# A change to a kernel

A Trainium2 kernel in raw Bass. Each change is traced through the code before it is run; then its result is given, and at the end why.

## The inputs

From the reference program:

~~~python
D_MODEL = 1024
BATCH = 1
SEQ = 1024
DEPTH = 1
CHUNK = 64
Q_BLOCK = 128
HEAD_DIM = 64
DA_HEADS = 4
DA_VDIM = 2 * HEAD_DIM
DA_QK_WIDTH = DA_HEADS * 2 * HEAD_DIM
DA_WIDTH = DA_HEADS * DA_VDIM
SB_HEADS = 8
SB_WIDTH = SB_HEADS * HEAD_DIM
MIX_WIDTH = DA_WIDTH + SB_WIDTH
IN_WIDTH = 2 * DA_QK_WIDTH + DA_WIDTH + 3 * SB_WIDTH
ROPE_THETA = 500000.0
ROPE_DIM = HEAD_DIM // 4
PEER_HEADS = 8
PEER_QDIM = 256
PEER_HALF = PEER_QDIM // 2
N_KEYS = 128
N_EXPERTS = N_KEYS * N_KEYS
PEER_TOPK = 16
PEER_TOKEN_BLOCK = 128
EPS = 1e-6
kernel_name = "hybrid_diffattn_stickbreaking_peer"
_drawn_inputs = setup_inputs
def setup_inputs(seed: int = 0) -> dict:
    key = jax.random.key(seed)
    ks = jax.random.split(key, 12)
    f32 = jnp.float32
    nrm = lambda k, shp, sc: jax.random.normal(k, shp, f32) * sc
    return {
        "x": nrm(ks[0], (BATCH, SEQ, D_MODEL), 1.0),
        "norm1_g": 1.0 + nrm(ks[1], (DEPTH, D_MODEL), 0.02),
        "w_in": nrm(ks[2], (DEPTH, D_MODEL, IN_WIDTH), D_MODEL ** -0.5),
        "da_qk_norm_g": 1.0 + nrm(ks[3], (DEPTH, 2, HEAD_DIM), 0.02),
        "da_lambda": nrm(ks[4], (DEPTH, 4, HEAD_DIM), 0.1),
        "da_subln_g": 1.0 + nrm(ks[5], (DEPTH, DA_VDIM), 0.02),
        "w_out": nrm(ks[6], (DEPTH, MIX_WIDTH, D_MODEL), MIX_WIDTH ** -0.5),
        "norm2_g": 1.0 + nrm(ks[7], (DEPTH, D_MODEL), 0.02),
        "peer_wq": nrm(ks[8], (DEPTH, D_MODEL, PEER_HEADS * PEER_QDIM), D_MODEL ** -0.5),
        "peer_keys": nrm(ks[9], (DEPTH, PEER_HEADS, 2, N_KEYS, PEER_HALF), PEER_HALF ** -0.5),
        "peer_u": nrm(ks[10], (DEPTH, N_EXPERTS, D_MODEL), D_MODEL ** -0.5),
        "peer_v": nrm(ks[11], (DEPTH, N_EXPERTS, D_MODEL), PEER_HEADS ** -0.5),
    }
def setup_inputs(seed=0):
    import zlib
    import numpy as np
    out = dict(_drawn_inputs(seed))
    spreads = {}
    factors = {'da_lambda': 126.824, 'da_subln_g': 2.898, 'norm2_g': 4.259}
    for name, (base, spread) in spreads.items():
        noise = np.random.default_rng([zlib.crc32(name.encode()), seed]).standard_normal(out[name].shape)
        drawn = base * np.exp(spread * noise) if base else spread * noise
        out[name] = __import__('jax').numpy.asarray(drawn.astype(out[name].dtype))
    for name, factor in factors.items():
        out[name] = (out[name] * factor).astype(out[name].dtype)
    return out
~~~

## The kernel

This version passes the check below. Parts that the changes do not touch are left out, as marked.

~~~python
import concourse.bass as bass
from concourse import mybir
from contextlib import ExitStack
F = mybir.dt.float32
R = mybir.dt.float32r
U32 = mybir.dt.uint32
ACT = mybir.ActivationFunctionType
ALU = mybir.AluOpType
AX = mybir.AxisListType
P = 128
T = 1024
D = 1024
C = D // P
TB = T // P
HALF = 512
PEER_HEADS = 8
K = 16
NK = 128
PICKS = PEER_HEADS * K
GB = 2
# ... lines 21 to 23 left out
def project(nc, a_hi, a_lo, ident, cos_d, sin_d, x_d, norm_g_d, w_d, qk_g_d, qT_d, kT_d, v_d):
    G = 6
    ITEMS = 8
    HD = 64
    NH = HALF // HD
    ROT = HD // 4 // 2
    with ExitStack() as c:
        def sb(name, shape, dt=F):
            return c.enter_context(nc.sbuf_tensor(name, shape, dt))
        def sem(name):
            return c.enter_context(nc.semaphore(name))
# ... lines 35 to 87 left out
        def _(sp):
# ... lines 89 to 106 left out
            sp.dma_start(gain[:, :], norm_g_d.unsqueeze(0).to_broadcast([P, D])).then_inc(small_in, 16)
            sp.dma_start(qk_gain[:, :, :], qk_g_d.unsqueeze(0).to_broadcast([P, 2, HD])).then_inc(small_in, 16)
# ... lines 109 to 126 left out
        def _(pool):
            pool.memset(neg_half[:, :], -0.5).then_inc(const_ok, 1)
            pool.wait_ge(const_ok, 1)
            def split_low(g, part):
                s = slice(2 * part, 2 * part + 2)
                pool.wait_ge(w_hi_ok, 4 * g + part + 1)
                pool.tensor_tensor(w_lo[:, g % 2, s], w_raw[:, s], w_hi[:, g % 2, s].bitcast(F),
                                   ALU.subtract).then_inc(w_lo_ok, 1)
# ... lines 135 to 150 left out
        def _(act):
            def split_high(g, part):
# ... lines 153 to 156 left out
                act.activation(w_hi[:, g % 2, s], w_raw[:, s], ACT.Copy).then_inc(w_hi_ok, 1)
            def take_block(tb):
                act.wait_ge(tr_ok, tb + 1)
                act.activation(a_hi[:, :, tb * P:(tb + 1) * P], tr_ps[:, tb % 2], ACT.Copy).then_inc(hi_ok, 1)
# ... lines 161 to 176 left out
            for g in range(G):
                for k in range(ITEMS):
# ... lines 179 to 185 left out
                    else:
                        slot = out_slot(stored)
                        act.wait_ge(pr_ok, n + 1)
                        act.activation(slot, pr_ps[:, n % 4], ACT.Copy,
                                       scale=HD ** -0.5 if g == 3 else 1.0).then_inc(st_ok, 1)
# ... lines 191 to 193 left out
                if g in (1, 2):
                    for pair in range(4):
                        for half in range(2):
                            slot = out_slot(stored)
                            act.wait_ge(qt_ok, 4 * (g - 1) + pair + 1)
                            act.activation(slot, tr_ps[:, pair % 2, 4 * half:4 * half + 4],
                                           ACT.Copy).then_inc(st_ok, 1)
                            stored += 1
        @block.vector
        def _(dve):
            def low(tb):
                dve.wait_ge(hi_ok, tb + 1)
                s = slice(tb * P, (tb + 1) * P)
                dve.tensor_tensor(a_lo[:, :, s], tr_ps[:, tb % 2], a_hi[:, :, s].bitcast(F),
                                  ALU.subtract).then_inc(lo_ok, 1)
# ... lines 209 to 214 left out
            for tb in range(TB + 1):
                if tb < TB:
                    dve.wait_ge(rstd_ok, tb + 1)
                    dve.scalar_tensor_tensor(out=x[:, tb % 4], in0=x[:, tb % 4], scalar=rstd[:, tb:tb + 1],
                                             in1=gain[:, :], op0=ALU.mult, op1=ALU.mult).then_inc(xs_ok, 1)
# ... lines 220 to 224 left out
            for g in range(2):
# ... lines 226 to 231 left out
                dve.tensor_scalar(qk_ss[:, g], qk_ss[:, g], 1.0 / HD, EPS, ALU.mult, ALU.add).then_inc(qvar_ok, 1)
                dve.wait_ge(qrstd_ok, g + 1)
                flat = qk[:, g].rearrange("p b (h d) -> p (b h) d", d=HD)
                dve.tensor_tensor(flat, flat, qk_rstd[:, g].rearrange("p b h -> p (b h)").unsqueeze(2)
                                  .to_broadcast([P, TB * NH, HD]), ALU.mult).then_inc(scaled, 1)
                dve.wait_ge(scaled, g + 1)
                dve.tensor_tensor(flat, flat, qk_gain[:, g].unsqueeze(1).to_broadcast([P, TB * NH, HD]),
                                  ALU.mult).then_inc(gained, 1)
                dve.wait_ge(gained, g + 1)
                for part in range(2):
# ... lines 242 to 253 left out
                    dve.tensor_tensor(t[3], q1, si, ALU.mult).then_inc(rot_mul, 1)
# ... lines 255 to 258 left out
        def _(pe):
# ... lines 260 to 266 left out
            def item(g, k):
# ... lines 268 to 273 left out
                if g in (3, 4):
                    wide = slice((k % 2) * HALF, (k % 2) * HALF + HALF)
# ... lines 276 to 302 left out
def route(nc, a_hi, a_lo, x_first, ident, x_d, w_out_d, norm_g_d, wq_d, keysT_d, h_d, score_d):
# ... lines 304 to 306 left out
    with ExitStack() as c:
        def sb(name, shape, dt=F):
            return c.enter_context(nc.sbuf_tensor(name, shape, dt))
        def sem(name):
            return c.enter_context(nc.semaphore(name))
# ... lines 312 to 352 left out
        def _(sp):
# ... lines 354 to 366 left out
            sp.dma_start(gain[:, :], norm_g_d.unsqueeze(0).to_broadcast([P, D])).then_inc(small_in, 16)
# ... lines 368 to 387 left out
        def _(pool):
            pool.memset(neg_half[:, :], -0.5).then_inc(const_ok, 1)
            pool.wait_ge(const_ok, 1)
            def split_low(g):
                for part in range(4):
                    s = slice(2 * part, 2 * part + 2)
                    pool.wait_ge(w_hi_ok, g)
                    pool.tensor_tensor(w_lo[:, g % 2, s], w_raw[:, s], w_hi[:, g % 2, s].bitcast(F),
                                       ALU.subtract).then_inc(w_lo_ok, 1)
            for part in (0, 2):
                s = slice(2 * part, 2 * part + 2)
                pool.wait_ge(first_hi, part + 1)
                pool.tensor_tensor(w_lo[:, 0, s], w_raw[:, s], w_hi[:, 0, s].bitcast(F),
                                   ALU.subtract).then_inc(first_lo[part], 1)
# ... lines 402 to 411 left out
        def _(act):
            def split_high(g):
# ... lines 414 to 416 left out
                act.activation(w_hi[:, g % 2], w_raw[:, :, :], ACT.Copy).then_inc(w_hi_ok, 1)
# ... lines 418 to 423 left out
            def take_block(tb):
                act.wait_ge(tr_ok, tb + 1)
                act.activation(a_hi[:, :, tb * P:(tb + 1) * P], tr_ps[:, :, :], ACT.Copy).then_inc(hi_ok, 1)
            for part in range(4):
                s = slice(2 * part, 2 * part + 2)
                act.wait_ge(first_in[part], 16)
                act.activation(w_hi[:, 0, s], w_raw[:, s], ACT.Copy).then_inc(first_hi, 1)
# ... lines 431 to 438 left out
            for n in range(SCORED):
# ... lines 440 to 442 left out
                act.activation(qT[:, n % 2], pr_ps[:, n % 4], ACT.Copy).then_inc(q_ok, 1)
# ... lines 444 to 446 left out
        def _(dve):
# ... lines 448 to 456 left out
            def scale(tb):
                dve.wait_ge(rstd_ok, tb + 1)
                dve.scalar_tensor_tensor(out=x_first[:, tb] if tb < GB else xs[:, tb % 2], in0=h[:, tb],
                                         scalar=rstd[:, tb:tb + 1], in1=gain[:, :], op0=ALU.mult,
                                         op1=ALU.mult).then_inc(xs_ok, 1)
            def low(tb):
                dve.wait_ge(hi_ok, tb + 1)
                s = slice(tb * P, (tb + 1) * P)
                dve.tensor_tensor(a_lo[:, :, s], tr_ps[:, :, :], a_hi[:, :, s].bitcast(F),
                                  ALU.subtract).then_inc(lo_ok, 1)
            for part in (1, 3):
                s = slice(2 * part, 2 * part + 2)
                dve.wait_ge(first_hi, part + 1)
                dve.tensor_tensor(w_lo[:, 0, s], w_raw[:, s], w_hi[:, 0, s].bitcast(F),
                                  ALU.subtract).then_inc(first_lo[part], 1)
# ... lines 472 to 475 left out
            for tb in range(TB + 2):
                if tb < TB:
                    add(1, tb)
                if 1 <= tb <= TB:
                    mean(tb - 1)
                    scale(tb - 1)
# ... lines 482 to 489 left out
        def _(pe):
# ... lines 491 to 510 left out
            def query_item(n):
# ... lines 512 to 514 left out
                wide = slice((k % 2) * HALF, (k % 2) * HALF + HALF)
                cols = slice(k // 2 * P, k // 2 * P + P)
                passes = [(w[:, g % 2, ch, cols], a[:, ch, wide]) for ch in range(C)
# ... lines 518 to 546 left out
def hidden(nc, x_hi, x_lo, x_first, iota, iota16, ident, uT_d, u_d, score_d, hid_d, gate_d, pick_v, pick_act,
           blocks=TB):
    H = PEER_HEADS
    SLOTS = 16
    TOK = P // SLOTS
    BATCH = TOK // 2
    STAGE = 64
    PER = STAGE // TOK
# ... lines 555 to 557 left out
    W = TD // 2
    NO_GATES = GB * SLOTS
    LAG = (SLOTS // 2, SLOTS)
    with ExitStack() as c:
        def sb(name, shape, dt=F):
            return c.enter_context(nc.sbuf_tensor(name, shape, dt))
        def sem(name):
            return c.enter_context(nc.semaphore(name))
        u_raw = sb("u_raw", [P, C, P])
        u_hi = sb("u_hi", [P, 2, C, P], R)
# ... lines 568 to 577 stand in the diff
        top_ix = sb("top_ix", [P, H, 2, K], U32)
        top_ixf = sb("top_ixf", [P, H, 2, K])
        best = sb("best", [P, H, K])
        pick = sb("pick", [P, H, K], U32)
        pick_part = sb("pick_part", [P, 2, H, K], U32)
        pick_partf = top.rearrange("p h c k -> p c h k")
        expert = sb("expert", [P, 2, H, K])
        share = sb("share", [P, H, K])
# ... lines 586 to 594 stand in the diff
        found = sb("found", [P, GB, D])
        hid_ps = c.enter_context(nc.psum_tensor("hid_ps", [P, 2, 2, HALF], F))
        gate_ps = c.enter_context(nc.psum_tensor("gate_ps", [P, TOK, NK], F))
        turn_ps = c.enter_context(nc.psum_tensor("turn_ps", [P, 4, P], F))
        score_in = sem("score_in")
        u_in = sem("u_in")
        u_hi_ok = sem("u_hi_ok")
        u_lo_ok = sem("u_lo_ok")
# ... lines 603 to 611 stand in the diff
        ranked = sem("ranked")
        looked = sem("looked")
# ... lines 614 to 619 stand in the diff
        late_in = [sem("late_in0"), sem("late_in1")]
        late_dotted = [sem("late_dotted0"), sem("late_dotted1")]
        pick_gelu = sem("pick_gelu")
        block = c.enter_context(nc.Block())
        def late(g):
            return score[:, g * PEER_HEADS:(g + 1) * PEER_HEADS].rearrange("p h n -> p (h n)")
        def late_picks(s):
            return [(g, s * LAG[g] // SLOTS) for g in range(GB) if s * LAG[g] % SLOTS == 0]
        @block.sync
        def _(sp):
            def load_u(j):
                sp.dma_start(u_raw[:, :, :], uT_d[bass.ds(j, 1)].rearrange("o p c i -> p (o c) i"))\
                    .then_inc(u_in, 16)
            def load_scores(tb):
                sp.dma_start(score[:, :, :],
                             score_d[bass.ds(tb, 1)].rearrange("o t (h n) -> t (o h) n", n=NK))\
                    .then_inc(score_in, 16)
            def store_gates(tb, s, n):
                cols = slice(n * NK // PARTS, (n + 1) * NK // PARTS)
                sp.wait_ge(gate_ok, (tb - GB) * SLOTS + s + PER)
                sp.dma_start(gate_d[bass.ds(2 * (tb - GB) + s // PER, 1), :, cols].rearrange("o i j t -> i (o j) t"),
                             stage[:, s // PER, cols]).then_inc(stage_out[s // PER], 16)
            def body(tb, phase, ahead, last):
                for s in range(SLOTS):
                    j = tb * SLOTS + s
                    if not (last and s >= SLOTS - 2):
                        sp.wait_ge(u_lo_ok, j + 2)
                        load_u(j + 2)
                    if phase == 0 and s == 7:
                        sp.wait_ge(looked, LOOKS)
                        load_scores(1)
                    if phase == 1 and s == 0:
                        sp.wait_ge(looked, LOOKS * 2)
                        load_scores(2)
                    if s == 15 and ahead and phase:
                        sp.wait_ge(looked, LOOKS * (tb + 2))
                        load_scores(tb + 2)
                    sp.wait_ge(hid_ok, j + 1)
                    sp.dma_start(hid_d[bass.ds(j, 1)].rearrange("o i t -> i (o t)"),
                                 hid[:, s % 2]).then_inc(hid_out[s % 2], 16)
                    if s % PER < PARTS and s >= PER and phase >= GB:
                        store_gates(tb, 0, s % PER)
                    elif s < PARTS and phase > GB:
                        store_gates(tb - 1, PER, s)
# ... lines 664 to 667 left out
            for tb in range(GB + 1):
                body(tb, tb, True, False)
            with sp.Fori(GB + 1, blocks - 2) as tb:
                body(tb, GB + 1, True, False)
            body(blocks - 2, GB + 1, False, False)
            body(blocks - 1, GB + 1, False, True)
            for n in range(PARTS):
                store_gates(blocks - 1, PER, n)
            for s in range(2):
                sp.wait_ge(hid_out[s], 16 * blocks * SLOTS // 2)
                sp.wait_ge(stage_out[s], 16 * PARTS * (blocks - GB))
        @block.scalar
        def _(act):
            def exponents(tb):
                act.wait_ge(ranked, RANKS * tb + 10)
                act.activation(share[:, :, :], share[:, :, :], ACT.Exp).then_inc(exped, 1)
            def round_u(j, s, first):
                act.wait_ge(u_in, 16 * (j + 1))
# ... lines 686 to 701 stand in the diff
                    if not (last and s == SLOTS - 1):
                        round_u(j + 1, (s + 1) % 2, phase == 0 and s == 0)
                    if phase == 0 and s == 6:
# ... lines 705 to 712 stand in the diff
                    act.activation(hid[:, s % 2].rearrange("p (h n) -> p h n", h=2),
                                   hid_ps[:, s % 2, :, 0:W], ACT.Gelu).then_inc(hid_ok, 1)
                    if phase < GB:
                        continue
                    if phase > GB and s % PER == 0:
                        act.wait_ge(stage_out[s // PER], 16 * PARTS * (tb - GB))
                    act.wait_ge(gate_mm, j - NO_GATES + 1)
                    t0 = (s % PER) * TOK
                    act.activation(stage[:, s // PER, :, t0:t0 + TOK].rearrange("p j t -> p t j"),
                                   gate_ps[:, :, :], ACT.Copy).then_inc(gate_ok, 1)
            round_u(0, 0, True)
            for tb in range(GB + 1):
                body(tb, tb, False)
            with act.Fori(GB + 1, blocks - 1) as tb:
                body(tb, GB + 1, False)
            body(blocks - 1, GB + 1, True)
            for g in range(GB):
                act.wait_ge(dotted[g], PICKS - LAG[g])
                act.wait_ge(late_dotted[g], LAG[g])
            act.activation(pick_act[:, :, :], pick_act[:, :, :], ACT.Gelu).then_inc(pick_gelu, 1)
        @block.gpsimd
        def _(pool):
            def low_u(j, s):
# ... lines 736 to 741 stand in the diff
                    .then_inc(found_in[g], 16)
            def gather_late(g, n):
                if n:
                    pool.wait_ge(late_dotted[g], n)
                else:
                    pool.wait_ge(looked, LOOKS * blocks)
                k = PICKS - LAG[g] + n
# ... lines 749 to 778 stand in the diff
            with pool.Fori(GB + 1, blocks - 1) as tb:
                body(tb, GB + 1, False)
            body(blocks - 1, GB + 1, True)
# ... lines 782 to 802 stand in the diff
            def keys_first_values(tb):
                reached(score_in, 16 * (tb + 1))
                for h, half in streams:
                    last = dve.max(top[:, h, half, 0:8], score[:, 2 * h + half])
                last.then_inc(ranked, 1)
            def keys_first_indices(tb):
                reached(ranked, RANKS * tb + 1)
# ... lines 810 to 828 left out
            def pair_sums(tb):
                reached(ranked, RANKS * tb + 5)
                dve.tensor_copy(top_ixf[:, :, :, :], top_ix[:, :, :, :])
                dve.tensor_tensor(cand[:, :, :, :], top[:, :, 0].unsqueeze(3).to_broadcast([P, H, K, K]),
                                  top[:, :, 1].unsqueeze(2).to_broadcast([P, H, K, K]),
# ... lines 834 to 851 left out
            def pairs_second(tb):
# ... lines 853 to 855 left out
                last.then_inc(tables, 1)
                dve.wait_ge(tables, TABLES * tb + 1)
                dve.tensor_tensor(share[:, :, :], best[:, :, :],
                                  best[:, :, 0:1].to_broadcast([P, H, K]), ALU.subtract).then_inc(ranked, 1)
# ... lines 860 to 869 left out
            def sum_shares(tb):
                dve.wait_ge(exped, tb + 1)
                dve.tensor_reduce(total[:, 0], share[:, :, :], AX.X, ALU.add).then_inc(looked, 1)
                dve.wait_ge(looked, LOOKS * tb + 7)
                dve.reciprocal(total[:, 1], total[:, 0]).then_inc(tables, 1)
                dve.wait_ge(tables, TABLES * tb + 2)
                dve.tensor_tensor(share[:, :, :], share[:, :, :],
                                  total[:, 1].unsqueeze(2).to_broadcast([P, H, K]), ALU.mult).then_inc(looked, 1)
            def look_equal(tb, half):
# ... lines 879 to 882 left out
                dve.tensor_tensor(cand[:, :, :, :], pick_partf[:, half].unsqueeze(3).to_broadcast([P, H, K, K]),
                                  iota16[:, :].unsqueeze(1).unsqueeze(1).to_broadcast([P, H, K, K]),
                                  ALU.is_equal).then_inc(looked, 1)
            def look_times(tb, half):
                dve.wait_ge(looked, LOOKS * tb + 3 * half + 1)
                dve.tensor_tensor(cand[:, :, :, :], cand[:, :, :, :],
                                  top_ixf[:, :, half].unsqueeze(2).to_broadcast([P, H, K, K]),
                                  ALU.mult).then_inc(looked, 1)
# ... lines 891 to 909 stand in the diff
                if s == 1:
                    keys_first_indices(tb)
                if s == 2:
                    keys_take_out(tb)
                if s == 3:
                    keys_second_values(tb)
# ... lines 916 to 940 left out
                    sum_shares(tb)
            def flat(t):
                return t.rearrange("p h k -> p (h k)")
            def keep_picks(g):
                dve.wait_ge(looked, LOOKS * (g + 1))
                dve.scalar_tensor_tensor(out=pick_u[:, g], in0=flat(expert[:, 0]), scalar=float(NK),
# ... lines 947 to 957 stand in the diff
                                         op0=ALU.mult, op1=ALU.mult,
                                         accum_out=pick_act[:, g, bass.ds(n, 1)]).then_inc(dotted[g], 1)
                if not last:
                    dve.wait_ge(dotted[g], n + 1)
                    dve.tensor_copy(pick_now[:, g:g + 1], pick_u[:, g, bass.ds(n + 1, 1)]).then_inc(pick_ok[g], 1)
            def dot_late(g, n):
                k = PICKS - LAG[g] + n
                dve.wait_ge(late_in[g], 16 * (n + 1))
                dve.scalar_tensor_tensor(out=late(g), in0=late(g), scalar=1.0, in1=x_first[:, g],
                                         op0=ALU.mult, op1=ALU.mult,
                                         accum_out=pick_act[:, g, k:k + 1]).then_inc(late_dotted[g], 1)
            def body(tb, phase, last):
# ... lines 970 to 976 stand in the diff
                    else:
                        dot(0, j - 1 - LAG[0], False)
                        if phase > 1 or s:
                            dot(1, j - 1 - LAG[1], False)
                    if last and s:
                        for g, n in late_picks(s - 1):
                            dot_late(g, n)
                    if not last:
                        rank(tb + 1, s)
                if phase == 0:
                    keep_picks(1)
                elif not last:
                    read_tables(tb + 1, phase == 1)
            for s in range(SLOTS):
                rank(0, s)
            keep_picks(0)
            for tb in range(GB + 1):
                body(tb, tb, False)
            with dve.Fori(GB + 1, blocks - 1) as tb:
                body(tb, GB + 1, False)
            body(blocks - 1, GB + 1, True)
            for g in range(GB):
                dot(g, PICKS - LAG[g] - 1, True)
            for g, n in late_picks(SLOTS - 1):
                dot_late(g, n)
            dve.wait_ge(pick_gelu, 1)
            dve.tensor_tensor(pick_act[:, :, :], pick_act[:, :, :], pick_share[:, :, :], ALU.mult)
        @block.tensor
        def _(pe):
            def turn(tb):
                pe.wait_ge(looked, LOOKS * (tb + 1))
                for n, src in enumerate((expert[:, 0], expert[:, 1], share[:, :, :])):
                    last = pe.transpose(turn_ps[:, n], src.rearrange("p h k -> p (h k)"), ident[:, :])
                last.then_inc(turned, 1)
            def body(tb, phase, last):
                for s in range(SLOTS):
                    j = tb * SLOTS + s
                    pe.wait_ge(u_lo_ok, j + 1)
                    if not (phase == 0 and s < 2):
                        pe.wait_ge(hid_ok, j - 1)
                    n = 0
                    for ch in range(C):
                        for w, x in ((u_hi, x_hi), (u_hi, x_lo), (u_lo, x_hi)):
                            for half in range(2):
                                mm = pe.matmul(hid_ps[:, s % 2, half, 0:W], w[:, s % 2, ch],
                                               x[:, ch, GB * P + half * W:GB * P + (half + 1) * W],
                                               start=n == 0, stop=n == 3 * C - 1)
                            n += 1
                    mm.then_inc(hid_mm, 1)
                    if s == 15 and phase and not last:
                        turn(tb + 1)
                    if phase < GB:
# ... lines 1029 to 1041 stand in the diff
            with pe.Fori(GB + 1, blocks - 1) as tb:
                body(tb, GB + 1, False)
            body(blocks - 1, GB + 1, True)
def attend(nc, ident, mask_da_d, mask_sb_d, mix_hi, mix_lo, lam_d, sub_g_d, qT_d, kT_d, v_d):
    HEADS_A = 4
    HEADS_B = 8
    HD = 64
# ... lines 1049 to 1052 left out
    SCALE = HD ** -0.5
    LAMBDA_INIT = 0.8 - 0.6
    PER = 4
# ... lines 1056 to 1062 left out
    with ExitStack() as c:
        def sb(name, shape, dt=F):
            return c.enter_context(nc.sbuf_tensor(name, shape, dt))
        def sem(name):
            return c.enter_context(nc.semaphore(name))
        mask_raw = sb("mask_raw", [P, 2, P])
        mask = sb("mask", [P, 2, P], R)
        unit = sb("unit", [P, P], R)
# ... lines 1071 to 1093 left out
        s_ps = c.enter_context(nc.psum_tensor("s_ps", [P, 2, T], F))
        wT_ps = c.enter_context(nc.psum_tensor("wT_ps", [P, 2, PER, P], F))
        o_ps = c.enter_context(nc.psum_tensor("o_ps", [P, HALF], F))
        oT_ps = c.enter_context(nc.psum_tensor("oT_ps", [P, HALF], F))
# ... lines 1098 to 1148 left out
        def _(sp):
# ... lines 1150 to 1155 left out
            sp.dma_start(lam[:, :, :], lam_d.unsqueeze(0).to_broadcast([P, 4, HD])).then_inc(small_in, 16)
            sp.dma_start(sub_g[:, :], sub_g_d.unsqueeze(0).to_broadcast([P, P])).then_inc(small_in, 16)
# ... lines 1158 to 1166 left out
        def _(pool):
            pool.memset(half_neg[:, :], -0.5).then_inc(setup, 1)
            pool.wait_ge(setup, 1)
            for h in range(HEADS_A):
# ... lines 1171 to 1173 left out
                pool.tensor_tensor(osq[:, :, :], o[:, h % 2], o[:, h % 2], ALU.mult).then_inc(sq_ok, 1)
# ... lines 1175 to 1177 left out
        def _(act):
            def exps(u):
                h, i = units[u]
                for part in range(2):
# ... lines 1182 to 1185 left out
                    act.activation(prob[:, u % 3, part, 0:(i + 1) * P], s_ps[:, m % 2, 0:(i + 1) * P], ACT.Exp,
                                   scale=SCALE, bias=npeak[:, m % 4:m % 4 + 1],
                                   accum_out=zsum[:, u % 4, part:part + 1]).then_inc(p_ok, 1)
            def take_pieces(u):
                h, i = units[u]
                for n, blocks in enumerate(pieces(i)):
# ... lines 1192 to 1195 left out
                    act.activation(wT[:, at % 4, 0:len(blocks)], wT_ps[:, at % 2, 0:len(blocks)],
                                   ACT.Copy).then_inc(wT_ok, 1)
            def mix_high(h, half):
                act.wait_ge(oT_ok, 2 * h + half + 1)
                act.activation(mix_hi[:, h, half * HALF:(half + 1) * HALF], oT_ps[:, :],
                               ACT.Copy).then_inc(hi_ok, 1)
# ... lines 1202 to 1214 left out
            def softplus_part(n):
# ... lines 1216 to 1222 left out
                act.activation(soft[:, n % 2, w], soft[:, n % 2, w], ACT.Exp, scale=-1.0).then_inc(e_ok, 1)
# ... lines 1224 to 1230 left out
            def mix_high_b(k):
# ... lines 1232 to 1234 left out
                act.activation(mix_hi[rows, 4 + h // 2, half * HALF:(half + 1) * HALF], o_half(k)[rows, :],
                               ACT.Copy).then_inc(hib_ok, 1)
# ... lines 1237 to 1244 left out
        def _(dve):
            def peaks(u):
                h, i = units[u]
                for part in range(2):
# ... lines 1249 to 1255 left out
                    dve.tensor_scalar(npeak[:, m % 4:m % 4 + 1], peak[:, m % 4:m % 4 + 1], -SCALE, None,
                                      ALU.mult).then_inc(npeak_ok, 1)
            def combine_parts(u):
# ... lines 1259 to 1265 left out
                dve.scalar_tensor_tensor(out=ratio[:, u % 4:u % 4 + 1], in0=zsum[:, u % 4, 0:1],
                                         scalar=neg_lam[:, 0:1], in1=zinv[:, u % 4, 1:2],
                                         op0=ALU.mult, op1=ALU.mult).then_inc(ratio_ok, 1)
                dve.wait_ge(ratio_ok, u + 1)
                dve.scalar_tensor_tensor(out=prob[:, u % 3, 0, w], in0=prob[:, u % 3, 1, w],
                                         scalar=ratio[:, u % 4:u % 4 + 1], in1=prob[:, u % 3, 0, w],
                                         op0=ALU.mult, op1=ALU.add).then_inc(w_ok, 1)
            def output(u):
# ... lines 1274 to 1277 left out
                dve.tensor_scalar(o[:, h % 2, i], o_ps[:, 0:P], zinv[:, u % 4, 0:1], None,
                                  ALU.mult).then_inc(o_ok, 1)
            def mean_square(h):
# ... lines 1281 to 1285 left out
                dve.tensor_scalar(var[:, 0], var[:, 0], 1.0 / P, EPS, ALU.mult, ALU.add).then_inc(var_ok, 1)
            def normed(h):
                dve.wait_ge(rstd_ok, h + 1)
                dve.tensor_tensor(o[:, h % 2], o[:, h % 2], var[:, 1].unsqueeze(2).to_broadcast([P, TB, P]),
                                  ALU.mult).then_inc(on_ok, 1)
                dve.wait_ge(on_ok, 2 * h + 1)
                dve.tensor_tensor(o[:, h % 2], o[:, h % 2], sub_g[:, :].unsqueeze(1).to_broadcast([P, TB, P]),
                                  ALU.mult).then_inc(on_ok, 1)
            def mix_low(h, half):
                s = slice(half * HALF, (half + 1) * HALF)
                dve.wait_ge(hi_ok, 2 * h + half + 1)
                dve.tensor_tensor(mix_lo[:, h, s], oT_ps[:, :], mix_hi[:, h, s].bitcast(F),
                                  ALU.subtract).then_inc(lo_ok, 1)
# ... lines 1299 to 1303 left out
            dve.tensor_tensor(lam_prod[:, :, :], lam[:, 0:4:2], lam[:, 1:4:2], ALU.mult).then_inc(lam_ok, 1)
# ... lines 1305 to 1307 left out
            dve.tensor_tensor(neg_lam[:, :], lam_exp[:, 1:2], lam_exp[:, 0:1], ALU.subtract).then_inc(lam_ok, 1)
# ... lines 1309 to 1329 left out
            def logs(n):
# ... lines 1331 to 1338 left out
                dve.tensor_tensor_scan(logw[:, n % 2, w][:, ::-1], ones[:, w], soft[:, n % 2, w][:, ::-1],
                                       0.0, ALU.mult, ALU.subtract).then_inc(scan_ok, 1)
# ... lines 1341 to 1343 left out
            def take_pieces_b(n):
                h, i = units_b[n]
                for m, blocks in enumerate(pieces(i)):
# ... lines 1347 to 1352 left out
                    dve.tensor_copy(wT[:, at % 4, 0:len(blocks)],
                                    wT_ps[:, at % 2, 0:len(blocks)]).then_inc(wTb_ok, 1)
            def mix_low_b(k):
# ... lines 1356 to 1359 left out
                dve.tensor_tensor(mix_lo[rows, 4 + h // 2, s], o_half(k)[rows, :],
                                  mix_hi[rows, 4 + h // 2, s].bitcast(F), ALU.subtract).then_inc(lob_ok, 1)
# ... lines 1362 to 1463 left out
def weigh(nc, v_d, hid_d, gate_d, h_d, pick_v, pick_act, out_d):
# ... lines 1465 to 1468 left out
    PICK = PICKS // GROUPS
    PAIRS = GROUPS // 2
    BANKS = 4
    with ExitStack() as c:
        def sb(name, shape, dt=F):
            return c.enter_context(nc.sbuf_tensor(name, shape, dt))
        def sem(name):
            return c.enter_context(nc.semaphore(name))
# ... lines 1477 to 1484 left out
        pick_now = sb("pick_now4", [P, 2, GB, PICK], U32)
# ... lines 1486 to 1497 left out
        pick_ok = sem("pick_ok4")
# ... lines 1499 to 1503 left out
        def _(sp):
# ... lines 1505 to 1521 left out
            for tb in list(range(GB, TB)) + list(range(GB)):
                if tb >= GB:
                    sp.wait_ge(added, DENSE * (GROUPS - 1) + tb - GB + 1)
                else:
                    sp.wait_ge(picked[tb], PICKS)
# ... lines 1527 to 1529 left out
        def _(act):
            def high(p, s, first):
# ... lines 1532 to 1535 left out
                act.activation(v_hi[:, s], v_raw[:, s], ACT.Copy).then_inc(v_hi_ok, 1)
                act.wait_ge(gated, g + 1)
                act.activation(a_hi[:, s], act_in[:, s], ACT.Copy).then_inc(a_hi_ok, 1)
# ... lines 1539 to 1544 left out
        def _(pool):
            def low(p, s):
                g = 2 * p + s
                pool.wait_ge(pick_ok, g + 1)
                pool.wait_ge(v_hi_ok, g + 1)
                pool.tensor_tensor(v_lo[:, s], v_raw[:, s], v_hi[:, s].bitcast(F),
                                   ALU.subtract).then_inc(v_lo_ok, 1)
# ... lines 1552 to 1557 left out
                pool.tensor_tensor(a_lo[:, s], act_in[:, s], a_hi[:, s].bitcast(F),
                                   ALU.subtract).then_inc(a_lo_ok, 1)
# ... lines 1560 to 1563 left out
        def _(dve):
            def gates(p, s):
                dve.wait_ge(a_in[s], 32 * p + 32)
                a = act_in[:, s].rearrange("p j (q t) -> p j q t", t=STAGE)
                dve.tensor_tensor(a, a, gate_in[:, s].rearrange("p q j t -> p j q t"),
                                  ALU.mult).then_inc(gated, 1)
# ... lines 1570 to 1573 left out
            def add_pick(p, s, n, first):
                k = PICK * (2 * p + s) + n
                dve.wait_ge(found_in[s][n], 16 * GB * (p + 1))
                for b in range(GB):
                    if not first:
                        dve.wait_ge(picked[b], k)
                    dve.scalar_tensor_tensor(out=acc[:, b], in0=found[:, s, b, n],
                                             scalar=pick_act[:, b, bass.ds(k, 1)], in1=acc[:, b],
                                             op0=ALU.mult, op1=ALU.add).then_inc(picked[b], 1)
            def hand_out(p, s):
# ... lines 1584 to 1586 left out
                dve.tensor_copy(pick_now[:, s], pick_v[:, :, bass.ds(PICK * (2 * p + s), PICK)])\
                    .then_inc(pick_ok, 1)
            def body(p, first, last):
                for s in range(2):
                    g = 2 * p + s
                    adds(g, 0, 2)
                    if not (last and s == 1):
                        gates(p + s, 1 - s)
                    adds(g, 2, 3)
                    add_pick(p, s, 0, first and s == 0)
                    adds(g, 3, 5)
                    add_pick(p, s, 1, False)
                    adds(g, 5, DENSE)
                    if not last:
                        hand_out(p + 1, s)
# ... lines 1602 to 1643 left out
def layer(nc, x, norm1_g, w_in, qk_norm_g, lam, subln_g, w_out, norm2_g, wq, keysT, uT, u, v, ident_d, iota_d,
          mask_da_d, mask_sb_d, cos_d, sin_d, out):
    def dram(name, shape):
        return nc.dram_tensor(name, shape, F, kind="Internal").ap()
# ... lines 1648 to 1654 left out
    with ExitStack() as outer:
        pick_v = outer.enter_context(nc.sbuf_tensor("pick_v", [P, GB, PICKS], U32))
        pick_act = outer.enter_context(nc.sbuf_tensor("pick_act", [P, GB, PICKS], F))
        with ExitStack() as c:
            def sb(name, shape, dt=F):
                return c.enter_context(nc.sbuf_tensor(name, shape, dt))
# ... lines 1661 to 1663 left out
            iota = sb("iota", [P, NK])
# ... lines 1665 to 1714 left out
~~~

## The check

Each version is built for the chip and then run in the instruction-level simulator with its race detector on. The run must end, and the outputs must be finite and agree with the reference within bounds. A version can fail by a data race, a semaphore race, a deadlock, NaN or inf, wrong values, a read of memory that it has not written, or a refusal by the build. The simulator fills memory that was never written with NaN and refuses most reads of bytes that still belong to an earlier tile.

## Change 1, to the kernel above

~~~diff
--- before.py
+++ after.py
@@ -568,10 +568,8 @@
         u_lo = sb("u_lo", [P, 2, C, P], R)
         hid = sb("hid", [P, 2, TD])
         stage = sb("stage", [P, 2, NK, STAGE])
-        row_hot = sb("row_hot", [P, 2, BATCH, NK], R)
-        col_hot = sb("col_hot", [P, 2, BATCH, NK])
-        col_hi = sb("col_hi", [P, 2, BATCH, NK], R)
-        col_lo = sb("col_lo", [P, 2, BATCH, NK], R)
+        row_hot = sb("row_hot", [P, 2, TOK, NK])
+        col_gate = sb("col_gate", [P, 2, TOK, NK])
         score = sb("score", [P, 2 * H, NK])
         cand = score.rearrange("p (h x) (y b) -> p h (x y) b", x=2, b=K)
         top = sb("top", [P, H, 2, K])
@@ -586,9 +584,9 @@
         total = sb("total", [P, 2, H])
         row_t = sb("row_t", [P, P])
         col_t = sb("col_t", [P, P])
-        g_hi = sb("g_hi", [P, P], R)
-        g_lo = sb("g_lo", [P, P])
+        g_t = sb("g_t", [P, P])
         tick = sb("tick", [P, 1])
+        pulse = sb("pulse", [P, 1])
         pick_u = sb("pick_u", [P, GB, PICKS], U32)
         pick_share = sb("pick_share", [P, GB, PICKS])
         pick_now = sb("pick_now", [P, GB], U32)
@@ -603,9 +601,9 @@
         hid_mm = sem("hid_mm")
         hid_ok = sem("hid_ok")
         hid_out = [sem("hid_out0"), sem("hid_out1")]
+        row_ok = sem("row_ok")
         col_ok = sem("col_ok")
-        col_hi_ok = sem("col_hi_ok")
-        col_lo_ok = sem("col_lo_ok")
+        table_ok = sem("table_ok")
         gate_mm = sem("gate_mm")
         gate_ok = sem("gate_ok")
         stage_out = [sem("stage_out0"), sem("stage_out1")]
@@ -614,6 +612,8 @@
         exped = sem("exped")
         turned = sem("turned")
         tables = sem("tables")
+        kept = sem("kept")
+        pulse_ok = sem("pulse_ok")
         pick_ok = [sem("pick_ok0"), sem("pick_ok1")]
         found_in = [sem("found_in0"), sem("found_in1")]
         dotted = [sem("dotted0"), sem("dotted1")]
@@ -686,16 +686,6 @@
                 if not first:
                     act.wait_ge(hid_mm, j - 1)
                 act.activation(u_hi[:, s], u_raw[:, :, :], ACT.Copy).then_inc(u_hi_ok, 1)
-            def col_high(j, s, first):
-                for b in range(2):
-                    act.wait_ge(col_ok, 2 * j + b + 1)
-                    if not first:
-                        act.wait_ge(gate_mm, j)
-                    for i in range(BATCH):
-                        t = s * TOK + BATCH * b + i
-                        last = act.activation(col_hi[:, b, i], col_hot[:, b, i], ACT.Copy,
-                                              scale=g_hi[:, t:t + 1].bitcast(F))
-                    last.then_inc(col_hi_ok, 1)
             def body(tb, phase, last):
                 for s in range(SLOTS):
                     j = tb * SLOTS + s
@@ -705,8 +695,6 @@
                         exponents(0)
                     if s == (14 if phase == 0 else 12) and not last:
                         exponents(tb + 1)
-                    if phase >= GB:
-                        col_high(j - NO_GATES, s, phase == GB and s == 0)
                     if not (phase == 0 and s < 2):
                         act.wait_ge(hid_out[s % 2], 8 * (j - s % 2))
                     act.wait_ge(hid_mm, j + 1)
@@ -736,6 +724,8 @@
                 pool.wait_ge(u_hi_ok, j + 1)
                 pool.tensor_tensor(u_lo[:, s % 2], u_raw[:, :, :], u_hi[:, s % 2].bitcast(F),
                                    ALU.subtract).then_inc(u_lo_ok, 1)
+            def pause():
+                pool.tensor_tensor(pulse[:, :], pulse[:, :], pulse[:, :], ALU.mult)
             def gather(g):
                 pool.indirect_dma_start(found[:, g], None, u_d,
                                         bass.IndirectOffsetOnAxis(ap=pick_now[:, g:g + 1], axis=0))\
@@ -749,30 +739,35 @@
                 pool.indirect_dma_start(late(g), None, u_d,
                                         bass.IndirectOffsetOnAxis(ap=pick_u[:, g, k:k + 1], axis=0))\
                     .then_inc(late_in[g], 16)
+            def row_hots(tb, s, early):
+                j = (tb - GB) * SLOTS + s
+                if s == 0:
+                    pool.wait_ge(table_ok, tb - GB + 1)
+                    pause()
+                if not (early and s < 2):
+                    pool.wait_ge(gate_mm, j - 1)
+                    pause()
+                for i in range(TOK):
+                    t = s * TOK + i
+                    last = pool.tensor_scalar(row_hot[:, s % 2, i], iota[:, :], row_t[:, t:t + 1], None, ALU.is_equal)
+                last.then_inc(row_ok, 1)
             def body(tb, phase, last):
                 for s in range(SLOTS):
                     j = tb * SLOTS + s
+                    if phase >= GB:
+                        row_hots(tb, s, phase == GB)
                     if not (last and s == SLOTS - 1):
                         low_u(j + 1, s + 1)
-                    if phase < GB:
-                        for g in range(GB):
-                            if j >= LAG[g]:
-                                pool.wait_ge(pick_ok[g], j - LAG[g] + 1)
-                                gather(g)
-                    else:
-                        for b in range(2):
-                            t0 = s * TOK + BATCH * b
-                            pool.wait_ge(col_ok, 2 * (j - NO_GATES) + b + 1)
-                            if not (phase == GB and s == 0):
-                                pool.wait_ge(gate_mm, j - NO_GATES)
-                            pool.wait_ge(pick_ok[b], j - LAG[b] + 1)
-                            pool.tensor_tensor(col_lo[:, b], col_hot[:, b],
-                                               g_lo[:, t0:t0 + BATCH].unsqueeze(2).to_broadcast([P, BATCH, NK]),
-                                               ALU.mult).then_inc(col_lo_ok, 1)
-                            gather(b)
+                    for g in range(GB):
+                        if phase >= GB or j >= LAG[g]:
+                            pool.wait_ge(pick_ok[g], j - LAG[g] + 1)
+                            pause()
+                            gather(g)
                     if last:
                         for g, n in late_picks(s):
                             gather_late(g, n)
+            pool.memset(pulse[:, :], 0.0).then_inc(pulse_ok, 1)
+            pool.wait_ge(pulse_ok, 1)
             low_u(0, 0)
             for tb in range(GB + 1):
                 body(tb, tb, False)
@@ -782,21 +777,15 @@
         @block.vector
         def _(dve):
             streams = [(h, half) for h in range(H) for half in range(2)]
-            wide = iota[:, :].unsqueeze(1).to_broadcast([P, BATCH, NK])
-            def one_hots(tb, s, first):
+            def gate_columns(tb, s, early):
                 j = (tb - GB) * SLOTS + s
-                for b in range(2):
-                    t0 = s * TOK + BATCH * b
-                    if not first:
-                        dve.wait_ge(gate_mm, j)
-                        dve.wait_ge(col_lo_ok, 2 * j - 1 + b)
-                        dve.wait_ge(col_hi_ok, 2 * j - 1 + b)
-                    dve.tensor_tensor(row_hot[:, b], wide,
-                                      row_t[:, t0:t0 + BATCH].unsqueeze(2).to_broadcast([P, BATCH, NK]),
-                                      ALU.is_equal)
-                    dve.tensor_tensor(col_hot[:, b], wide,
-                                      col_t[:, t0:t0 + BATCH].unsqueeze(2).to_broadcast([P, BATCH, NK]),
-                                      ALU.is_equal).then_inc(col_ok, 1)
+                if not (early and s < 2):
+                    dve.wait_ge(gate_mm, j - 1)
+                for i in range(TOK):
+                    t = s * TOK + i
+                    last = dve.tensor_scalar(col_gate[:, s % 2, i], iota[:, :], col_t[:, t:t + 1], g_t[:, t:t + 1],
+                                             ALU.is_equal, ALU.mult)
+                last.then_inc(col_ok, 1)
             def reached(semaphore, value):
                 dve.wait_ge(semaphore, value)
                 dve.memset(tick[:, :], 0.0)
@@ -891,19 +880,16 @@
             def look_sum(tb, half):
                 dve.wait_ge(looked, LOOKS * tb + 3 * half + 2)
                 dve.tensor_reduce(expert[:, half], cand[:, :, :, :], AX.X, ALU.add).then_inc(looked, 1)
-            TABLES = 4
+            TABLES = 2
             def read_tables(tb, first):
                 dve.wait_ge(turned, tb - GB + 1)
                 if not first:
-                    dve.wait_ge(col_hi_ok, 2 * SLOTS * (tb - GB))
-                    dve.wait_ge(col_lo_ok, 2 * SLOTS * (tb - GB))
+                    dve.wait_ge(row_ok, SLOTS * (tb - GB))
+                    dve.wait_ge(col_ok, SLOTS * (tb - GB))
                 dve.tensor_copy(row_t[:, :], turn_ps[:, 0])
                 dve.tensor_copy(col_t[:, :], turn_ps[:, 1])
-                dve.tensor_copy(g_hi[:, :], turn_ps[:, 2]).then_inc(tables, 1)
-                dve.wait_ge(tables, TABLES * tb + 3)
-                dve.tensor_tensor(g_lo[:, :], turn_ps[:, 2], g_hi[:, :].bitcast(F),
-                                  ALU.subtract).then_inc(tables, 1)
-                dve.wait_ge(tables, TABLES * tb + 4)
+                dve.tensor_copy(g_t[:, :], turn_ps[:, 2]).then_inc(table_ok, 1)
+                dve.wait_ge(table_ok, tb - GB + 1)
             def rank(tb, s):
                 if s == 0:
                     keys_first_values(tb)
@@ -947,11 +933,9 @@
                                          in1=flat(expert[:, 1]), op0=ALU.mult, op1=ALU.add)
                 dve.scalar_tensor_tensor(out=pick_v[:, g], in0=flat(expert[:, 1]), scalar=float(NK),
                                          in1=flat(expert[:, 0]), op0=ALU.mult, op1=ALU.add)
-                dve.tensor_copy(pick_share[:, g], flat(share[:, :, :])).then_inc(tables, 1)
-                dve.wait_ge(tables, TABLES * g + 3)
+                dve.tensor_copy(pick_share[:, g], flat(share[:, :, :])).then_inc(kept, 1)
+                dve.wait_ge(kept, g + 1)
                 dve.tensor_copy(pick_now[:, g:g + 1], pick_u[:, g, 0:1]).then_inc(pick_ok[g], 1)
-                dve.memset(tick[:, :], 0.0).then_inc(tables, 1)
-                dve.wait_ge(tables, TABLES * g + 4)
             def dot(g, n, last):
                 dve.wait_ge(found_in[g], 16 * (n + 1))
                 dve.scalar_tensor_tensor(out=found[:, g], in0=found[:, g], scalar=1.0, in1=x_first[:, g],
@@ -970,7 +954,7 @@
                 for s in range(SLOTS):
                     j = tb * SLOTS + s
                     if phase >= GB:
-                        one_hots(tb, s, phase == GB and s == 0)
+                        gate_columns(tb, s, phase == GB)
                     if phase == 0:
                         if s % 2 and s > 1:
                             dot(0, s // 2 - 1, False)
@@ -1029,13 +1013,11 @@
                         continue
                     if not (phase == GB and s == 0):
                         pe.wait_ge(gate_ok, j - NO_GATES)
+                    pe.wait_ge(row_ok, j - NO_GATES + 1)
+                    pe.wait_ge(col_ok, j - NO_GATES + 1)
                     for t in range(TOK):
-                        b, i = t // BATCH, t % BATCH
-                        if i == 0:
-                            pe.wait_ge(col_hi_ok, 2 * (j - NO_GATES) + b + 1)
-                            pe.wait_ge(col_lo_ok, 2 * (j - NO_GATES) + b + 1)
-                        pe.matmul(gate_ps[:, t], row_hot[:, b, i], col_hi[:, b, i], start=True, stop=False)
-                        mm = pe.matmul(gate_ps[:, t], row_hot[:, b, i], col_lo[:, b, i], start=False, stop=True)
+                        mm = pe.matmul(gate_ps[:, t], row_hot[:, s % 2, t], col_gate[:, s % 2, t],
+                                       start=True, stop=True)
                     mm.then_inc(gate_mm, 1)
             for tb in range(GB + 1):
                 body(tb, tb, False)
~~~

### Trace

1. Hunks in order.
   - Buffers: `row_hot` becomes F [P,2,TOK,NK]. `col_hot`, `col_hi` and `col_lo` give way to F `col_gate`. `g_hi` and `g_lo` become `g_t`. `pulse` [P,1] is new.
   - Semaphores: `row_ok`, `table_ok`, `kept` and `pulse_ok` come in; `col_hi_ok` and `col_lo_ok` go.
   - Scalar: `col_high` and its call are removed.
   - Pool: `pause`, `row_hots`, one gather loop for all phases, and a memset of `pulse` are added.
   - Vector: `gate_columns` replaces `one_hots`. `TABLES` drops from 4 to 2. `read_tables` and `keep_picks` are reworked.
   - Tensor: one F matmul per token replaces two R matmuls.

2. Space. TOK = 128/16 = 8 and BATCH = 4. Old: four buffers of 2·4·128·4 = 4096 B, 16384 B in all. New: two of 2·8·128·4 = 8192 B, also 16384 B. The tables shrink by 512 B and `pulse` is tiny, so nothing grows materially. Semaphores rise by two net.

3. Matmul legality. Are both operands of one dtype? `row_hot` and `col_gate` are both F. Each output `gate_ps[:, t]` is 128 fp32 = 512 B, four to a bank, inside one bank. `start=True, stop=True` on each means nothing accumulates afterwards. The PSUM page says `first_mm` clears bits and not data, so the three earlier tokens in a bank keep their values.

4. Values. `(iota == col_t[:, t]) * g_t[:, t]` is the one-hot column scaled by the gate. `row_hot` is 0 or 1. The product over picks gives the sum of gates at (row, column), as hi plus lo did. For s = 15, t runs over 120 to 127, inside P. The two pointer scalars on Vector are both F, so they share one dtype, as the Vector scalar-operand page requires. Pool touches only SBUF.

5. `tables` counts. `pairs_second` increments once and `reciprocal` once, so tb = 0 waits for 1 and 2, and tb = 1 for 3 and 4. With `TABLES = 2` these agree. The former third and fourth increments, in `keep_picks` and `read_tables`, are gone with their waits. In the printed lines, Vector alone raises the semaphore.

6. `table_ok`. `read_tables(2, True)` runs at the end of body 1, raises it to 1 and waits for 1. `read_tables(3, False)` waits for 2. Pool at tb = 2, s = 0 waits for 1. `row_t` is copied two instructions before the incremented one on the in-order Vector queue, so its data is covered. Overwriting for tb = 3 waits for `row_ok` 16 and `col_ok` 16, exactly the sixteen slots of tb = 2. The last Pool reads of the old `row_t` are covered.

7. Double buffering. Local slot j = 0 and 1 (`early and s < 2`) use fresh halves. j = 2 waits for `gate_mm` 1, meaning gate 0 has finished reading half 0. j = 17, a middle trip, waits for 16, so gate 15 is done with half 1. Both producers use this rule, and Tensor waits for `row_ok` and `col_ok` at j + 1. No read meets a half still being written.

8. Deadlock at tb = 2, s = 0. Pool waits for `table_ok` before `low_u(33)`. The table needs `turn(2)`, after hidden slot 31, which needs `u_lo_ok` 32, issued by Pool in slot 30. Vector slot 31 needs gathers from slot 30 or earlier. No cycle.
   Steady slot j: Pool's gather needs `pick_ok` from Vector's dot of slot j. Vector's `gate_columns(j)` needs gate j-2, which needs Pool's `row_hots(j-2)`, already passed. Scalar's `exponents` at s = 12 needs gate 11, which needs both producers' slot 11; Vector can reach slot 12 without it. The printed lines show no cycle. Lines 916 to 940 are left out, so the exact slot of some ranking steps is not visible.

9. `keep_picks`. `pick_u` is written first, the `pick_share` copy raises `kept` to g + 1, and Vector waits for it before `pick_now` reads `pick_u`. g = 0 waits for 1 and g = 1 for 2. The dropped `tick` memset only made up the old count of four.

10. `pause()` is `pool.tensor_tensor(pulse[:, :], pulse[:, :], pulse[:, :], ALU.mult)`. Who writes what it reads? First the memset, which raises `pulse_ok` and is waited for. After that, each pause reads what the previous pause wrote, and pause carries no increment. Is there some other chain?
   - j = 8 to j = 9, g = 0: `pick_ok[0]` 2 comes from a dot fed by the gather issued after the first pause. A chain may be argued there, through a DMA.
   - j = 16: for g = 0, `pool.wait_ge(pick_ok[0], 9)`, pause, gather. Then for g = 1, `pool.wait_ge(pick_ok[1], 1)`, pause. That value 1 was raised by `keep_picks(1)` on Vector, independently of the g = 0 pause. No semaphore orders the second pause's read after the first's write.
   - tb = 3, s = 0: wait `table_ok` 2, pause, wait `gate_mm` 15, pause. Neither value depends on the first of these pauses.

11. Does Pool's program order close it? The GPSIMD page says a Pool instruction reading partitions another core wrote needs a wait. Here each core reads its own partitions, so the chip is probably sound and the value stays 0.0. The check, however, has a race detector. The visible code places a completion wait between a same-engine write and its read, including `pool.memset(neg_half...)` followed by `const_ok`, and this diff's own `pulse_ok`. The repeated `tick` memset stands behind a wait each time and shows no read after write. The Trainium skill does not say what the detector accepts on Pool. Nothing printed closes the read of `pulse`.

12. Other removals. The Scalar waits on `gate_mm` and `col_ok` go with `col_high`. Its later `act.wait_ge(gate_mm, j - NO_GATES + 1)` still guards the `gate_ps` read, and Tensor's `gate_ok` wait guards the rewrite. The `pick_now` rewrite still follows `found_in`, so the gather has finished with it.

13. Weighing. Values, space, counts and slots all close. The one open access is the same-engine read after write of `pulse`, first unordered at j = 16 between the g = 0 and g = 1 gathers, and repeated in each later slot. Its value is harmless, but a detector that demands a semaphore for it would report a data race. The forecast is such a report, with a pass close behind if Pool order is accepted.

Verdict before the run: it fails with a data race (chance of passing: 45 in 100).

### Result

The version failed with a data race.

~~~text
RaceCondition: Single-core race (core 0)
READ(pulse) without proper synchronization with prior op WRITE(pulse) which is Pool instruction #92, but this READ is only synchronized with Pool instructions through #91.
Prior Instruction I-9853 :  PL TensorTensor wait:S[pick_ok0]>=1 out=[dt.float32@pulse_set:[[1, 128], [1, 1]]] in=[dt.float32@pulse_set:[[1, 128], [1, 1]], dt.float32@pulse_set:[[1, 128], [1, 1]]] op=AluOpType.mult 
Current Instruction I-9860 :  PL TensorTensor wait:S[pick_ok0]>=2 out=[dt.float32@pulse_set:[[1, 128], [1, 1]]] in=[dt.float32@pulse_set:[[1, 128], [1, 1]], dt.float32@pulse_set:[[1, 128], [1, 1]]] op=AluOpType.mult 
~~~

## Trying a fix

Step 10 found this: `pause()` rereads `pulse` with no completion signal. I-9853 waits `pick_ok0` 1 and I-9860 waits 2, so the report lands at j = 9, earlier than j = 16: the chain through the gather does not cover Pool instruction #92.

~~~diff
--- before.py
+++ after.py
@@ -587,5 +587,4 @@
         g_t = sb("g_t", [P, P])
         tick = sb("tick", [P, 1])
-        pulse = sb("pulse", [P, 1])
         pick_u = sb("pick_u", [P, GB, PICKS], U32)
         pick_share = sb("pick_share", [P, GB, PICKS])
@@ -614,5 +613,4 @@
         tables = sem("tables")
         kept = sem("kept")
-        pulse_ok = sem("pulse_ok")
         pick_ok = [sem("pick_ok0"), sem("pick_ok1")]
         found_in = [sem("found_in0"), sem("found_in1")]
@@ -725,6 +723,4 @@
                 pool.tensor_tensor(u_lo[:, s % 2], u_raw[:, :, :], u_hi[:, s % 2].bitcast(F),
                                    ALU.subtract).then_inc(u_lo_ok, 1)
-            def pause():
-                pool.tensor_tensor(pulse[:, :], pulse[:, :], pulse[:, :], ALU.mult)
             def gather(g):
                 pool.indirect_dma_start(found[:, g], None, u_d,
@@ -744,8 +740,6 @@
                 if s == 0:
                     pool.wait_ge(table_ok, tb - GB + 1)
-                    pause()
                 if not (early and s < 2):
                     pool.wait_ge(gate_mm, j - 1)
-                    pause()
                 for i in range(TOK):
                     t = s * TOK + i
@@ -762,11 +756,8 @@
                         if phase >= GB or j >= LAG[g]:
                             pool.wait_ge(pick_ok[g], j - LAG[g] + 1)
-                            pause()
                             gather(g)
                     if last:
                         for g, n in late_picks(s):
                             gather_late(g, n)
-            pool.memset(pulse[:, :], 0.0).then_inc(pulse_ok, 1)
-            pool.wait_ge(pulse_ok, 1)
             low_u(0, 0)
             for tb in range(GB + 1):
~~~

No access to `pulse` remains, while each wait still stands before the gather or `tensor_scalar` that needs it. The earlier kernel already issued gathers straight after `pick_ok` in its first phases, and placed several Pool waits in a row. No other count changes, and space shrinks by one column. The new risk is a loop-valued wait directly before an indirect gather, which the earlier kernel did not print, or a second fault that the first one hid. Chance of passing: 77 in 100.

The patched version passed the check.

The run confirms that with `pulse` and `pause()` gone the version passes; it was not run on a chip. The patch cures the race by removing the shared scratch, not by ordering it. It gives up the placeholder instruction between a wait and the gather or row build behind it, and the memset of `pulse` with its `pulse_ok` wait; the other waits and the single fp32 matmul per token stay. The removals ran together, so none is proven alone.

## Why change 1 failed

The rule that decides the case comes from the message: for the race detector, Pool queue order does not order a read after an earlier write by the same engine, and a chain through a gather carries the gather's completion, not that of a compute instruction issued before it, where Pool has neither waited for that instruction nor drained before the gather. Before the change no scratch stood here: in the first phases the gather followed its wait directly, and later the `col_lo` product, which raised `col_lo_ok`, stood between them.

On a chip this pair does no harm. The GPSIMD page requires a wait when a different core wrote the partitions; here each core rereads its own. A stale read also gives 0.0, from the memset waited for through `pulse_ok`, and nothing else reads `pulse`. Only the checker objects.

The trace in hindsight. The forecast was right, and step 10 found the buffer and the missing increment. Its "A chain may be argued there, through a DMA" does not hold as an ordering of `pulse`. Step 13 therefore misplaces the start: "first unordered at j = 16" should be j = 8 to j = 9. Step 11 left open whether the detector accepts Pool order; the result shows that it does not for this read. Its reading that each core stays on its own partitions stands. Step 8's deadlock check has lines 916 to 940 left out; the patched version ran to its end.

To carry over. When a change adds a Pool instruction that reads bytes which an earlier Pool compute instruction wrote, check that the read waits, directly or through a chain of semaphores, on an increment carried by that write or by a later compute instruction of the same engine, or that an explicit drain stands between them; a semaphore raised by a DMA that Pool issued behind that write, with no such wait or drain before the DMA, does not cover it for the race detector.
